# A change to a kernel

A Trainium2 kernel in raw Bass. Each change is traced through the code before it is run; then its result is given, and at the end why.

## The inputs

From the reference program:

~~~python
D_MODEL = 1024
BATCH = 1
SEQ = 512
DEPTH = 1
SSM_HEADS = 16
SSM_HEAD_DIM = 64
SSM_WIDTH = SSM_HEADS * SSM_HEAD_DIM
SSM_GROUPS = 2
SSM_STATE = 128
CONV_WIDTH = 4
CHUNK = 128
CONV_DIM = SSM_WIDTH + 2 * SSM_GROUPS * SSM_STATE
ATT_HEADS = 16
ATT_HEAD_DIM = 64
ATT_WIDTH = ATT_HEADS * ATT_HEAD_DIM
Q_BLOCK = 128
MIX_WIDTH = SSM_WIDTH + ATT_WIDTH
D_FF = 4 * D_MODEL
SPLITS = [SSM_WIDTH,
          SSM_WIDTH + CONV_DIM,
          SSM_WIDTH + CONV_DIM + SSM_HEADS,
          SSM_WIDTH + CONV_DIM + SSM_HEADS + ATT_WIDTH,
          SSM_WIDTH + CONV_DIM + SSM_HEADS + 2 * ATT_WIDTH,
          SSM_WIDTH + CONV_DIM + SSM_HEADS + 3 * ATT_WIDTH]
IN_COLS = SPLITS[-1] + ATT_HEADS
DEEPNORM_ALPHA = (2.0 * DEPTH) ** 0.25
DEEPNORM_BETA = (8.0 * DEPTH) ** -0.25
LN_EPS = 1e-5
RMS_EPS = 1e-5
HEAD_DIM = 64
N_Q_HEADS = 8
N_KV_HEADS = 2
Q_REP = N_Q_HEADS // N_KV_HEADS
ATTN_WIDTH = N_Q_HEADS * HEAD_DIM
KV_WIDTH = N_KV_HEADS * HEAD_DIM
WINDOW = 128
def setup_inputs(seed=0):
    out = dict(first_inputs(seed))
    for name, value in second_inputs(seed + 1).items():
        if name != "x":
            out[name + "_2"] = value
    return out
def setup_inputs(seed=0):
    import zlib
    import numpy as np
    out = dict(_drawn_inputs(seed))
    spreads = {}
    factors = {'conv_b': 6.241,
     'ln1_b': 2.981,
     'ln2_b': 3.117,
     'b_in_2': 3.012,
     'sinks_2': 50.595,
     'ln_v_g_2': 5.92,
     'ln_v_b_2': 25.869,
     'b_spatial_2': 4.199,
     'b_router_2': 3.664,
     'b_gate_2': 8.0,
     'b_up_2': 8.0,
     'b_down_2': 6.376,
     'ln2_b_2': 2.851,
     'b_out_2': 2.905}
    for name, (base, spread) in spreads.items():
        noise = np.random.default_rng([zlib.crc32(name.encode()), seed]).standard_normal(out[name].shape)
        drawn = base * np.exp(spread * noise) if base else spread * noise
        out[name] = __import__('jax').numpy.asarray(drawn.astype(out[name].dtype))
    for name, factor in factors.items():
        out[name] = (out[name] * factor).astype(out[name].dtype)
    return out
~~~

## The kernel

This version passes the check below. Parts that the changes do not touch are left out, as marked.

~~~python
from contextlib import ExitStack
import concourse.bass as bass
from concourse import mybir
F32 = mybir.dt.float32
BF16 = mybir.dt.bfloat16
I32 = mybir.dt.int32
U32 = mybir.dt.uint32
ALU = mybir.AluOpType
ACT = mybir.ActivationFunctionType
AX_X = mybir.AxisListType.X
P = 128
D = 1024
S = 512
T = S // P
KB = D // P
HALF = 512
# ... lines 17 to 30 left out
EXPERTS = 32
# ... lines 32 to 36 left out
CAP = 64
MAX_SLOTS = S * TOP_K // CAP + EXPERTS - 1
LIST = MAX_SLOTS + 1
MOST = S // CAP
NO_ROW = 4096.0
SLOT = 4096
RING = 4
# ... lines 44 to 78 left out
class Weights:
# ... lines 80 to 92 left out
    def view(self, key):
# ... lines 94 to 96 left out
        at = (n % RING) * SLOT
# ... lines 98 to 103 left out
    def load(self, sp, keys):
        for key in keys:
# ... lines 106 to 113 left out
            at = (n % RING) * SLOT
# ... lines 115 to 124 left out
    def step(ins):
        count[0] += 1
        ins.then_inc(sem, 1)
        eng.wait_ge(sem, count[0])
# ... lines 129 to 136 left out
def stage_prepare(nc, A, G):
    with ExitStack() as ctx:
        def sb(name, shape, dt=F32):
            return ctx.enter_context(nc.sbuf_tensor(name, shape, dt))
        sem = G.sem
# ... lines 142 to 153 left out
        ps = G.ps
# ... lines 155 to 164 left out
        def _(pool):
# ... lines 166 to 181 left out
            keep(G.tri, ALU.is_ge, 0, 1, -1, 0.0).then_inc(ident_ok, 1)
            keep(G.strict, ALU.is_gt, 0, 1, -1, 0.0).then_inc(ident_ok, 1)
            keep(G.late, ALU.is_ge, 0, 1, -1, NEG).then_inc(ident_ok, 1)
            keep(G.causal_bf, ALU.is_ge, 0, -1, 1, NEG).then_inc(ident_ok, 1)
            keep(G.before_bf, ALU.is_gt, 0, 1, -1, NEG).then_inc(ident_ok, 1)
            keep(halves, ALU.is_ge, 0, 1, -HEAD, 0.0).then_inc(consts, 1)
            pool.wait_ge(consts, 11)
            keep(halves, ALU.is_ge, HEAD - 1, -1, HEAD, 0.0).then_inc(ident_ok, 1)
# ... lines 190 to 193 left out
            for n, name in enumerate(("dt_bias", "f_bias", "a_log")):
                pool.dma_start(G.head_rows[:, 16 * n:16 * n + 16],
                               A[name][0:1, :].to_broadcast([P, 16])).then_inc(G.dtf_in, 16)
# ... lines 197 to 284 left out
def stage_streams(nc, A, G):
    with ExitStack() as ctx:
        def sb(name, shape, dt=F32):
            return ctx.enter_context(nc.sbuf_tensor(name, shape, dt))
        sem = G.sem
        ps = G.ps
# ... lines 291 to 318 left out
        G.stream_read, G.silu_done, G.gates_read, G.mod2_ok = f_read, acc_free, g_all, gstep
# ... lines 320 to 384 left out
        def _(pe):
# ... lines 386 to 413 left out
            def sums():
# ... lines 415 to 418 left out
                for t in range(T):
                    at = slice(t * P, (t + 1) * P)
# ... lines 421 to 526 left out
class Norm:
    def __init__(self, nc, ctx, G, name, gain, shift, rows=None):
        def sem(x):
            return G.sem(f"{name}_{x}")
        self.nc, self.G, self.gain, self.shift = nc, G, gain, shift
        self.u_ok, self.var_ok, self.root_ok = sem("u_ok"), sem("var_ok"), sem("root_ok")
        self.normed, self.step, self.gain_in = sem("normed"), sem("step"), sem("gain_in")
# ... lines 534 to 540 left out
    def load(self, eng):
        eng.dma_start(self.gb[:, 0, :], self.gain.to_broadcast([P, D])).then_inc(self.gain_in, 16)
        eng.dma_start(self.gb[:, 1, :], self.shift.to_broadcast([P, D])).then_inc(self.gain_in, 16)
    def moments(self, dve, t):
        nc, X = self.nc, self.G.X
# ... lines 546 to 556 left out
        nc, X = self.nc, self.G.X
# ... lines 558 to 562 left out
        nc, X = self.nc, self.G.X
# ... lines 564 to 569 left out
class OutProjection:
# ... lines 571 to 575 left out
        def sem(x):
            return G.sem(x)
        self.nc, self.A, self.G = nc, A, G
# ... lines 579 to 592 left out
        G = self.G
# ... lines 594 to 600 left out
        G = self.G
# ... lines 602 to 614 left out
    def squares(self, act, m, blocks):
        for b in blocks:
            i = KB * m + b
            if i >= 4:
                before = i - 4
                act.wait_ge(self.sq_added, (KB - 1) * (before // KB) + max(before % KB, 1))
# ... lines 621 to 625 left out
        nc, G, ln = self.nc, self.G, self.ln
# ... lines 627 to 640 left out
    def half(self, pe, t, h, k0, bank, depth, done):
        G = self.G
# ... lines 643 to 652 left out
    def att(self, pe, t, h, depth=range(KB)):
        self.half(pe, t, h, KB, self.ATT[t][h], depth, self.y_done)
# ... lines 655 to 661 left out
        G = self.G
# ... lines 663 to 670 left out
        nc, G = self.nc, self.G
# ... lines 672 to 692 left out
    def mean_square(self, dve, m):
        dve.wait_ge(self.ss_done, m + 1)
        self.nc.vector.tensor_scalar(self.rr[:, m, :], self.G.ps[:, self.SUM_BANK[m], 0:T], 1.0 / D, EPS, ALU.mult, ALU.add)\
# ... lines 696 to 701 left out
        nc, G, ln = self.nc, self.G, self.ln
# ... lines 703 to 743 left out
def stage_mixer(nc, A, G):
# ... lines 745 to 748 left out
    with ExitStack() as ctx:
        def sb(name, shape, dt=F32):
            return ctx.enter_context(nc.sbuf_tensor(name, shape, dt))
        sem = G.sem
        ps = G.ps
# ... lines 754 to 773 left out
        G.out = out
        block = G.block
        @block.sync
        def _(sp):
# ... lines 778 to 780 left out
            for j in range(PAIRS):
# ... lines 782 to 785 left out
                sp.dma_start(acsb, G.sums_dram[8 * g:8 * g + 8, c * P:(c + 1) * P].unsqueeze(0)
                             .to_broadcast([P, 8, P])).then_inc(acs_in, 16)
                if j:
                    sp.wait_ge(q["logits_read"], UNITS * j)
                sp.dma_start(nb[:], G.sums_dram[16 + 2 * j:18 + 2 * j, :].unsqueeze(0)
                             .to_broadcast([P, 2, S])).then_inc(nb_in, 16)
# ... lines 792 to 896 left out
        def _(pe):
# ... lines 898 to 919 left out
            def logits(U):
# ... lines 921 to 926 left out
                for a in range(2):
                    h = slice(HEAD * a, HEAD * a + HEAD)
# ... lines 929 to 951 left out
            def ssm_in(n):
                c, g = n // 2, n % 2
                at = slice(c * P, (c + 1) * P)
                if n >= 1:
                    pe.wait_ge(q["state_ready"], n)
                for b in range(4):
                    x = nc.tensor.transpose(ps[:, B_X, b * P:(b + 1) * P], G.xbcT[:, 4 * g + b, at], G.ident[:])
# ... lines 959 to 961 left out
                nc.tensor.transpose(ps[:, B_Y, 0:P], G.xbcT[:, 8 + g, at], G.ident[:])
                nc.tensor.matmul(ps[:, B_Y, P:2 * P], G.xbcT[:, 8 + g, at], G.xbcT[:, 10 + g, at],
# ... lines 964 to 1049 left out
        def _(dve):
# ... lines 1051 to 1082 left out
            def ssm_in(n):
                c, g = n // 2, n % 2
                heads = slice(16 * c + 8 * g, 16 * c + 8 * g + 8)
# ... lines 1086 to 1100 left out
            def ssm_out(n):
                c, g = n // 2, n % 2
                at = slice(c * P, (c + 1) * P)
                dve.wait_ge(q["y_done"], n + 1)
                for b in range(4):
                    x = nc.vector.scalar_tensor_tensor(out=ytmp[:, b, :], in0=G.xbcT[:, 4 * g + b, at],
# ... lines 1107 to 1110 left out
                z = G.mixT[:, 4 * g:4 * g + 4, at]
# ... lines 1112 to 1188 left out
def stage_ffn(nc, A, G):
    with ExitStack() as ctx:
        def sb(name, shape, dt=F32):
            return ctx.enter_context(nc.sbuf_tensor(name, shape, dt))
        sem = G.sem
        ps = G.ps
# ... lines 1195 to 1203 left out
        zeros, zeros_ok = sb("zeros", [P, D]), sem("zeros_ok")
# ... lines 1205 to 1224 left out
        def out_rows(t, h):
            return kept((("P2", "P3"), ("P4", "P5"))[t // 2][h])[:, t % 2, :]
        def bank(f, name, j):
            b = ps[:, seven.BANKS[name] + j, :]
            return b if f % 2 else b.rearrange("p (k n) -> p k n", k=2)
        @block.sync
        def _(sp):
            sp.wait_ge(out.y_done, T)
            ln.load(sp)
            G.W.upto(sp, G.W.index[("q2",)] + RING)
            sp.wait_ge(G.y_zeroed, 16 * (-(-(LIST - EXPERTS) * CAP // P)))
        @block.gpsimd
        def _(pool):
            pool.wait_ge(out.y_done, T)
            nc.gpsimd.memset(zeros[:], 0.0).then_inc(zeros_ok, 1)
        @block.scalar
        def _(act):
            act.wait_ge(zeros_ok, 1)
            for r in range(EXPERTS * CAP, LIST * CAP, P):
                n = min(P, LIST * CAP - r)
                act.dma_start(G.y_dram[r:r + n, :], zeros[0:n, :]).then_inc(G.y_zeroed, 16)
            for g in range(FG):
                for j in range(2):
                    act.wait_ge(seven.done, seven.product(2 * g, "P1", j))
                    nc.scalar.copy(result("C21", j), bank(2 * g, "P1", j)).then_inc(seven.p1_kept, 1)
                for name in seven.ORDER if g == 0 else ():
                    for j in range(2):
                        act.wait_ge(seven.done, seven.product(1, name, j))
                        nc.scalar.copy(kept(name)[:, j, :], bank(1, name, j)).then_inc(seven.kept_act, 1)
            def copy_x(t):
                act.wait_ge(turned, t + 1)
                for half in range(2 if t < T - 1 else 1):
                    nc.scalar.copy(G.hT[:, 4 * half:4 * half + 4, t * P:(t + 1) * P],
                                   ps[:, 2 * (t % 2) + half, :].rearrange("p (k n) -> p k n", n=P)).then_inc(h_ok, 1)
# ... lines 1259 to 1267 left out
        def _(pe):
# ... lines 1269 to 1298 left out
            def up_block(f, name, j, b):
                x, y = x_operand(f, seven.X_OF[name]), y_operand(f, seven.Y_OF[name])
                at = (2 * j + b) * P
                for k in range(4):
                    m = nc.tensor.matmul(bank(f, name, j)[:, b, :], y[:, k, at:at + P], x[:, k, :],
# ... lines 1304 to 1371 left out
        def _(dve):
# ... lines 1373 to 1441 left out
            def add(n):
                t, h = n // 2, n % 2
                y = out_rows(t, h)
# ... lines 1445 to 1457 left out
            for t in range(T):
                x, mv = G.X[:, t, :], ln.mv
                for h in range(2):
                    n = 2 * t + h
                    at = slice(h * HALF, (h + 1) * HALF)
                    add(n)
                    dve.wait_ge(dn_read, n + 1)
                    nc.vector.tensor_tensor(out_rows(t, h), out_rows(t, h), G.gate[:, 1, at], ALU.mult).then_inc(gated, 1)
                    dve.wait_ge(gated, 2 * t + h + 1)
                    nc.vector.scalar_tensor_tensor(out=x[:, at], in0=x[:, at], scalar=ALPHA, in1=out_rows(t, h),
                                                   op0=ALU.mult, op1=ALU.add).then_inc(summed, 1)
                    dve.wait_ge(summed, 2 * t + h + 1)
                    tail(nc.vector.bn_stats(ln.stats[:, t, h, :], x[:, at]))
# ... lines 1471 to 1481 left out
def stage_second(nc, A, G):
    NB = 2 * T
    with ExitStack() as ctx:
        def sb(name, shape, dt=F32):
            return ctx.enter_context(nc.sbuf_tensor(name, shape, dt))
        sem = G.sem
        ps = G.ps
# ... lines 1489 to 1506 left out
        b_out = sb("b_out_row", [P, D])
# ... lines 1508 to 1513 left out
        iota_i = sb("iota_int", [P, P], I32)
        tok_i = sb("token_int", [P, T], I32)
        place_i = sb("rank_of_place_int", [P, EXPERTS], I32)
# ... lines 1517 to 1519 left out
        def _(sp):
            w = [(sinks[:], A["sinks_2"][0:1, :].to_broadcast([P, Q_HEADS])),
                 (tb[:], A["b_in_2"][0:1, 640:1792].to_broadcast([P, 1152])),
                 (wsp[:], A["w_spatial_2"][0].rearrange("g t s -> t g s")),
                 (bsp_rows[:], A["b_spatial_2"][0]),
                 (lnr[:, 0, :], A["ln_v_g_2"][0:1, :].to_broadcast([P, HALF])),
                 (lnr[:, 1, :], A["ln_v_b_2"][0:1, :].to_broadcast([P, HALF])),
                 (b_out[:], A["b_out_2"][0:1, :].to_broadcast([P, D]))]
# ... lines 1528 to 1532 left out
            sp.dma_start(G.b_router[:], A["b_router_2"][0:1, :].to_broadcast([P, EXPERTS])).then_inc(G.router_in, 16)
            for t in range(T):
                sp.wait_ge(ln.ready, t + 1)
                for half in range(2):
                    sp.dma_start(G.h_dram[2 * t * P:2 * (t + 1) * P, :].rearrange("(p a) (n j) -> p a n j", a=2, n=2)[:, half],
                                 G.X[:, t, :].rearrange("p (n a j) -> p a n j", a=2, n=2)[:, half]).then_inc(G.h_out, 16)
        @block.gpsimd
        def _(pool):
            nc.gpsimd.tensor_copy(window[:, 0:P], G.before_bf[:]).then_inc(window_ok, 1)
            nc.gpsimd.tensor_copy(window[:, P:], G.causal_bf[:]).then_inc(window_ok, 1)
            nc.gpsimd.iota(iota_i[:], pattern=[[1, P]], base=0, channel_multiplier=0).then_inc(q["iota_ok"], 1)
            nc.gpsimd.iota(tok_i[:], pattern=[[P, T]], base=0, channel_multiplier=1).then_inc(q["iota_ok"], 1)
            nc.gpsimd.iota(place_i[:, 0:FIXED], pattern=[[1, FIXED]], base=EXPERTS - FIXED, channel_multiplier=0)\
                .then_inc(q["iota_ok"], 1)
            rounds = (EXPERTS - FIXED) // PERIOD
            for n, b in enumerate(LONG_FIRST):
                nc.gpsimd.iota(place_i[:, FIXED + b::PERIOD], pattern=[[1, rounds]], base=n * rounds, channel_multiplier=0)\
# ... lines 1550 to 1563 left out
        def _(act):
# ... lines 1565 to 1594 left out
            def copy_x(t):
                act.wait_ge(q["turned"], t + 1)
                for half in range(2 if t < T - 1 else 1):
                    nc.scalar.copy(G.hT[:, 4 * half:4 * half + 4, t * P:(t + 1) * P],
                                   ps[:, 4 + half, :].rearrange("p (k n) -> p k n", n=P)).then_inc(q["h_ok"], 1)
# ... lines 1600 to 1608 left out
        def _(pe):
# ... lines 1610 to 1645 left out
            def logits(n):
# ... lines 1647 to 1649 left out
                r = slice(HEAD * kv, HEAD * kv + HEAD)
# ... lines 1651 to 1669 left out
            def values(n):
# ... lines 1671 to 1674 left out
                for h in range(4):
                    out = ps[HEAD * (h % 2):HEAD * (h % 2) + HEAD, 6, (h // 2) * P:(h // 2 + 1) * P]
                    first = 0 if blk else 1
                    for b in range(first, 2):
                        m = nc.tensor.matmul(out, vt[:, blk - 1 + b, HEAD * kv:HEAD * kv + HEAD], pT[:, h, b, :],
                                             start=(b == first), stop=(b == 1))
# ... lines 1681 to 1737 left out
            def router(t):
# ... lines 1739 to 1741 left out
                for k in range(KB):
                    m = nc.tensor.matmul(ps[:, 6 + t % 2, 0:EXPERTS], G.hT[:, k, t * P:(t + 1) * P], G.w_router[:, k, :],
# ... lines 1744 to 1759 left out
        def _(dve):
            table = chain(dve, q["table_ok"])
            dve.wait_ge(q["iota_ok"], 3 + PERIOD)
            nc.vector.tensor_copy(G.place[:], place_i[0:EXPERTS, :])
            table(nc.vector.tensor_copy(G.iota[:], iota_i[:]))
            table(nc.vector.tensor_copy(G.tok[:], tok_i[:]))
            nc.vector.tensor_scalar(G.tok2[:], G.tok[:], 2.0, -NO_ROW, ALU.mult, ALU.add)
            nc.vector.tensor_copy(G.rank[:, 0:CAP], G.iota[:, 0:CAP])
            nc.vector.tensor_copy(G.rank[:, CAP:], G.iota[:, 0:CAP])
            nc.vector.tensor_scalar(G.steps[:], G.iota[:, 1:MOST], float(CAP), None, ALU.mult)
# ... lines 1770 to 1834 left out
            for n in range(NB):
# ... lines 1836 to 1846 left out
                first = 0 if n // 2 else 1
                if n:
                    dve.wait_ge(q["pv_done"], n)
                for h in range(2):
                    x = nc.vector.tensor_copy(pT[:, 2 * h:2 * h + 2, first:, :],
                                              ps[:, 4 + h, :].rearrange("p (h b n) -> p h b n", b=2, n=P)[:, :, first:, :])
# ... lines 1853 to 1888 left out
            def choose(t):
                dve.wait_ge(q["rl_done"], t + 1)
                nc.vector.tensor_tensor(G.logits[:, t, :], ps[:, 6 + t % 2, 0:EXPERTS], G.b_router[:], ALU.add)\
# ... lines 1892 to 1911 left out
def stage_route(nc, A, G):
    TK = T * TOP_K
    E = EXPERTS
    ctx = G.stage
    def sb(name, shape, dt=F32):
        return ctx.enter_context(nc.sbuf_tensor(name, shape, dt))
    sem = G.sem
    ps = G.ps
    X = G.experts
    top, idx, neg = G.top, G.top_at, G.neg_top
    iota, rank, steps, tok, tok2, place = G.iota, G.rank, G.steps, G.tok, G.tok2, G.place
# ... lines 1923 to 1933 left out
    col = sb("choice_col", [P, TK])
    rowf = sb("choice_rowf", [P, TK])
    kept, final = sb("choice_kept_back", [P, TK]), sb("final_slot", [P, 1])
    colhot = sb("col_onehot", [P, TK, P])
# ... lines 1938 to 1943 stand in the diff
    n_col, k_col, r_col, p_col, u_col = (sb(x, [E, 1]) for x in (
        "slots_col", "key_col", "rank_col", "place_col", "upto_col"))
    M = X.place_onehot
    diag = sb("place_diag", [E, E])
    tab = sb("upto_and_order", [E, 2, E])
    before = sb("slots_before", [E, E])
    Z = sb("slot_places", [E, LIST])
    upto = sb("upto_row", [P, 2, E])
    sef = sb("slot_expertf", [P, LIST])
    new = sb("slot_new", [P, LIST])
# ... lines 1954 to 1959 left out
    G.list_ok = list_ok
    share_ok, share_turned, tables_ok = (sem("rt_" + x) for x in ("share_ok", "share_turned", "gate_matrix_T_ok"))
    G.share_T_ok = tables_ok
    G.bias_sum = sem("rt_bias_sum")
# ... lines 1964 to 1969 left out
    def _(pool):
# ... lines 1971 to 1975 left out
        nc.gpsimd.indirect_dma_start(X.xg[:], None, G.h_dram[:, :], bass.IndirectOffsetOnAxis(X.ids[:, 0:1], 0),
                                     bounds_check=2 * S - 1, oob_is_err=False)\
# ... lines 1978 to 1989 left out
    def _(pe):
# ... lines 1991 to 2011 left out
        nc.tensor.matmul(ps[:, 6, 2 * E:3 * E], one, before[:], start=True, stop=True).then_inc(hop, 1)
        pe.wait_ge(Z_ok, 1)
        nc.tensor.matmul(ps[:, 7, 4 * E:4 * E + LIST], one, Z[:], start=True, stop=True).then_inc(hop, 1)
# ... lines 2015 to 2018 left out
        for c in range(TK):
            pe.wait_ge(q["hot_ok"], c // 8 + 1)
            x = nc.tensor.matmul(ps[:, 3, 0:2 * LIST], colhot[:, c, :],
                                 slothot[:, c].rearrange("p a s -> p (a s)"), start=(c == 0), stop=(c == TK - 1))
        x.then_inc(q["list_done"], 1)
        X.turn_bias(pe, ps, 0)
    @block.vector
    def _(dve):
# ... lines 2027 to 2033 stand in the diff
        dve.wait_ge(X.limit_ok, 1)
        step(nc.vector.tensor_copy(idxf[:], idx[:, :, 0:TOP_K]))
        step(nc.vector.tensor_tensor(oh[:], bc_mid(iota[:, 0:E], TK), bc_last(idxf[:].rearrange("p t k -> p (t k)"), E),
                                     ALU.is_equal))
# ... lines 2038 to 2049 left out
        eye, numbers, own = G.ident[0:E, 0:E], iota[0:E, 0:E], tok[0:E, 0:1]
        nc.vector.scalar_tensor_tensor(out=key[:], in0=nrow[0:E, :], scalar=float(E), in1=numbers, op0=ALU.mult,
# ... lines 2052 to 2059 left out
        step(nc.vector.tensor_scalar(M[:], place[:], r_col[:, 0:1], None, ALU.is_equal))
# ... lines 2061 to 2063 left out
        nc.vector.tensor_scalar(tab[:, 0, :], numbers, p_col[:, 0:1], n_col[:, 0:1], ALU.is_ge, ALU.mult)
# ... lines 2065 to 2071 left out
        nc.vector.tensor_scalar(before[:], ps[0:E, 6, 0:E], p_col[:, 0:1], n_col[:, 0:1], ALU.is_gt, ALU.mult)\
# ... lines 2073 to 2078 left out
        nc.vector.tensor_scalar(Z[:], iota[0:E, 0:LIST], u_col[:, 0:1], None, ALU.is_ge).then_inc(Z_ok, 1)
        step(nc.vector.tensor_tensor(cmpp[:], bc_last(sel[:], MOST - 1), bc_mid(steps[:], TK), ALU.is_ge))
        step(nc.vector.tensor_reduce(over[:], cmpp[:], AX_X, ALU.add))
        nc.vector.scalar_tensor_tensor(out=col[:], in0=over[:], scalar=-float(CAP), in1=sel[:], op0=ALU.mult, op1=ALU.add)
# ... lines 2083 to 2087 left out
        for h in range(2):
            at = slice(8 * h, 8 * h + 8)
            nc.vector.tensor_tensor(colhot[:, at, :], bc_mid(rank[:], 8), bc_last(col[:, at], P), ALU.is_equal)
            step(nc.vector.tensor_tensor(slothot[:, at, 0, :], bc_mid(iota[:, 0:LIST], 8), bc_last(sl[:, at], LIST),
                                         ALU.is_equal))
            step(nc.vector.tensor_tensor(slothot[:, at, 1, :], slothot[:, at, 0, :], bc_last(choice_gates[:, at], LIST),
                                         ALU.mult))
            x = slothot[:, at, 0, :].rearrange("p (t k) s -> p t k s", k=TOP_K)
# ... lines 2096 to 2098 left out
        nc.vector.scalar_tensor_tensor(out=rowf[:], in0=sl[:], scalar=float(CAP), in1=col[:], op0=ALU.mult, op1=ALU.add)
        step(nc.vector.tensor_scalar(final[:], upto[:, 0, E - 1:E], -2.0, None, ALU.add))
        step(nc.vector.tensor_scalar(kept[:], sl[:], final[:, 0:1], float(2 * LIST * CAP), ALU.is_ge, ALU.mult))
        step(nc.vector.tensor_tensor(rowf[:], rowf[:], kept[:], ALU.add))
        nc.vector.tensor_scalar(G.choice_row[:], rowf[:], float(MAX_SLOTS * CAP), None, ALU.min)
# ... lines 2104 to 2107 left out
        dve.wait_ge(hop, 4)
        step(nc.vector.tensor_scalar(sef[:], ps[:, 7, 4 * E:4 * E + LIST], float(E - 1), None, ALU.min))
        nc.vector.tensor_scalar(G.slot_bias[:], sef[:], 2.0 * KB, None, ALU.mult)
        nc.vector.tensor_scalar(G.slot_need[:], sef[:], 16.0, 16.0, ALU.mult, ALU.add)
# ... lines 2112 to 2117 stand in the diff
        for quarter in range(4):
            token_half, row_half = quarter // 2, quarter % 2
            x = nc.vector.tensor_scalar(G.slot_tokens[32 * quarter:32 * quarter + 32, :],
                                        ps[32 * token_half:32 * token_half + 32, 3, 0:LIST], NO_ROW + row_half,
                                        X.limit[32 * token_half:32 * token_half + 32, 0:1], ALU.add, ALU.min)
        x.then_inc(list_ok, 1)
def paired_rows(src, j):
    half = src[:, (j // 2) * 2 * P:(j // 2 + 1) * 2 * P]
    return half.rearrange("p (n k) -> p k n", k=2)[:, j % 2, :]
class Experts:
# ... lines 2128 to 2130 left out
    def __init__(self, nc, ctx, A, G):
        self.nc, self.A = nc, A
        self.ring = ctx.enter_context(nc.sbuf_tensor("expert_ring", [P, self.MATS + 1, KB, D], F32))
        self.bias_T = ctx.enter_context(nc.sbuf_tensor("expert_bias_T", [P, EXPERTS * 2 * KB], F32))
        self.b_down = ctx.enter_context(nc.sbuf_tensor("b_down_rows", [EXPERTS, D], F32))
        self.place_onehot = ctx.enter_context(nc.sbuf_tensor("place_onehot", [EXPERTS, EXPERTS], F32))
        self.b_rows = G.hT[0:EXPERTS, 0:4, :].rearrange("p (m k) s -> p m (k s)", m=2)
# ... lines 2138 to 2143 stand in the diff
        self.down_rows_in = ctx.enter_context(nc.semaphore("down_bias_rows_in"))
        self.share_T = ctx.enter_context(nc.sbuf_tensor("gate_matrix_T", [EXPERTS, S], F32))
        self.landed = [[ctx.enter_context(nc.semaphore(f"expert_landed{m}_{c}")) for c in range(self.PARTS)]
                       for m in range(self.MATS)]
    def load(self, sp, m, c, e, place=None):
        w = self.A[("w_gate_2", "w_up_2", "w_down_2")[m]][0]
        k0, nk = c * KB // self.PARTS, KB // self.PARTS
        if m < 2:
            src = w[bass.ds(e, 1), :, :].rearrange("a (p k) n -> p (a k) n", k=KB)[:, k0:k0 + nk, :]
        else:
            src = w[bass.ds(e, 1), k0 * P:(k0 + nk) * P, :].rearrange("a (p k) n -> p (a k) n", p=P)
# ... lines 2155 to 2160 left out
    def turn_bias(self, pe, ps, m):
        pe.wait_ge(self.rows_in[m], 16)
        for k in range(KB):
            rows = paired_rows(self.b_rows[:, m, (k % 2) * HALF:(k % 2 + 1) * HALF], k // 2)
            x = self.nc.tensor.matmul(ps[:, self.B_BIAS, (m * KB + k) * EXPERTS:(m * KB + k + 1) * EXPERTS],
# ... lines 2166 to 2171 left out
def stage_experts(nc, A, G):
    X = G.experts
    PARTS = X.PARTS
    ctx = G.stage
    def sb(name, shape, dt=F32):
        return ctx.enter_context(nc.sbuf_tensor(name, shape, dt))
    sem = G.sem
    ps = G.ps
    xg, ids = X.xg, X.ids
    xTg = sb("slot_xT_gate", [P, KB, CAP])
    x_now = G.hT[:, 2, :].rearrange("p (k c) -> p k c", c=CAP)
    gate_tok, up_tok, y = G.late_tiles[0:3]
    gt, up, sg = (x.rearrange("p (k c) -> p k c", c=CAP) for x in G.late_tiles[3:6])
    hT = G.late_tiles[6].rearrange("p (j n) -> p j n", n=P)
    xTu = G.late_tiles[7].rearrange("p (k c) -> p k c", c=CAP)
    tick = sb("tick", [1, 4])
    names = ("tick_ok ids_ok x_turned xg_ok xu_ok g_copied u_copied g_turned u_turned g_biased g_clamped sg_ok gated "
             "u_biased u_clamped hT_ok bias_added "
# ... lines 2190 to 2195 stand in the diff
    away, final_at = sb("tile_starts", [P, T]), sb("final_token_at", [P, 2, T])
    away_ok, at_ok, hot_ok, summed, merged = (sem("ex_" + x) for x in (
        "tile_starts_ok", "final_token_ok", "final_hot_ok", "tile_summed", "tile_merged"))
    SUMS = (4, 2, 6, 0)
# ... lines 2200 to 2210 left out
    lower, higher = slice(0, CAP), slice(CAP, P)
    block = G.block
    def loop(eng, body, ending=None):
        last = eng.value_load(G.last_slot[0:1, 0:1], min_val=EXPERTS - 1, max_val=MAX_SLOTS - 1)
# ... lines 2215 to 2220 left out
    def need(eng, i):
        src = G.slot_need[0:1, i:i + 1] if isinstance(i, int) else G.slot_need[0:1, bass.ds(i, 1)]
        return eng.value_load(src, min_val=16, max_val=16 * EXPERTS)
    @block.sync
    def _(sp):
# ... lines 2226 to 2229 left out
        for p in range(1, EXPERTS):
            end = sp.value_load(G.end_slot[0:1, p - 1:p], min_val=p, max_val=MAX_SLOTS)
            e = sp.value_load(G.order[0:1, p:p + 1], min_val=0, max_val=EXPERTS - 1)
            turns = [1, 2]
            if p + 1 < EXPERTS:
                following = sp.value_load(G.order[0:1, p + 1:p + 2], min_val=0, max_val=EXPERTS - 1)
# ... lines 2236 to 2244 left out
        for a, name in enumerate(("ln2_g_2", "ln2_b_2")):
            sp.dma_start(gain_shift[:, a, :], A[name][0:1, :].to_broadcast([P, D])).then_inc(q["gain_in"], 16)
# ... lines 2247 to 2251 left out
    def _(pool):
        def hold(i):
            if not (isinstance(i, int) and i == 0):
                pool.wait_ge(held, i)
            nc.gpsimd.tensor_tensor(tick[:, 1:2], tick[:, 0:1], tick[:, 0:1], ALU.add).then_inc(held, 1)
        def gather(i):
            at = slice(i, i + 1) if isinstance(i, int) else bass.ds(i, 1)
            nc.gpsimd.tensor_copy(ids[:], G.slot_tokens[:, at]).then_inc(q["ids_ok"], 1)
            pool.wait_ge(q["ids_ok"], i + 1)
            hold(i)
            nc.gpsimd.indirect_dma_start(xg[:], None, G.h_dram[:, :], bass.IndirectOffsetOnAxis(ids[:, 0:1], 0),
                                         bounds_check=2 * S - 1, oob_is_err=False)\
                .then_inc(G.xg_in, 16)
# ... lines 2265 to 2270 stand in the diff
        nc.gpsimd.memset(tick[:, 3:4], 0.0).then_inc(q["ids_ok"], 1)
        pool.wait_ge(q["x_turned"], 1)
        gather(1)
        last = loop(pool, body)
        before = pool.value_load(G.last_slot[0:1, 1:2], min_val=EXPERTS - 2, max_val=MAX_SLOTS - 2)
# ... lines 2276 to 2282 stand in the diff
            if n == KB:
                pool.wait_ge(q["g_done"], last + 1)
                nc.gpsimd.tensor_tensor(tick[:, 2:3], tick[:, 0:1], tick[:, 0:1], ALU.add).then_inc(q["stored"], 1)
                pool.wait_ge(q["stored"], 2)
            nc.gpsimd.indirect_dma_start(plain(n), None, G.y_dram[:, :],
                                         bass.IndirectOffsetOnAxis(G.choice_row[:, n:n + 1], 0)).then_inc(row_in[n], 16)
    @block.scalar
    def _(act):
# ... lines 2291 to 2299 left out
        def gate_copy(i):
            act.wait_ge(q["g_done"], i + 1)
            if not (isinstance(i, int) and i == 0):
                act.wait_ge(q["g_turned"], i)
            nc.scalar.copy(side_by_side(gate_tok), paired(ps[:, B_G, :])).then_inc(q["g_copied"], 1)
        def up_copy(i):
            act.wait_ge(q["u_done"], i + 1)
            if not (isinstance(i, int) and i == 0):
                act.wait_ge(q["u_turned"], i)
            nc.scalar.copy(side_by_side(up_tok), paired(ps[:, B_U, :])).then_inc(q["u_copied"], 1)
# ... lines 2310 to 2320 stand in the diff
            landed = need(act, i)
            flat_ring = X.ring[:].rearrange("p m k n -> p (m k n)")
            size = KB * D // PARTS
            for c in range(PARTS):
                act.wait_ge(X.landed[0][c], landed)
                nc.scalar.copy(flat_ring[:, c * size:(c + 1) * size], flat_ring[:, bass.ds(source + c * size, size)])\
                    .then_inc(moved[c], 1)
        def body(i, first):
# ... lines 2329 to 2336 stand in the diff
        act.wait_ge(q["bias_turned"], 1)
        nc.scalar.copy(X.bias_T[:].rearrange("p (e q) -> p q e", q=2 * KB),
                       ps[:, X.B_BIAS, :].rearrange("p (q e) -> p q e", e=EXPERTS)).then_inc(q["bias_ok"], 1)
        x_for_gate(0)
# ... lines 2341 to 2347 left out
        nc.scalar.activation(tick[:, 3:4], tick[:, 0:1], ACT.Sqrt).then_inc(q["root_ok"], 1)
# ... lines 2349 to 2352 left out
    def _(pe):
# ... lines 2354 to 2357 left out
        def turn_gate(i):
            pe.wait_ge(q["g_copied"], i + 1)
            if not (isinstance(i, int) and i == 0):
                pe.wait_ge(q["g_biased"], i)
            turn(gate_tok, B_GT, "g_turned")
        def turn_up(i):
            pe.wait_ge(q["u_copied"], i + 1)
            if not (isinstance(i, int) and i == 0):
                pe.wait_ge(q["u_biased"], i)
            turn(up_tok, B_UT, "u_turned")
        def product(rows, bank, m, parts, landed, slot=None):
            for c in parts:
# ... lines 2370 to 2373 left out
                for k in range(c * KB // PARTS, (c + 1) * KB // PARTS):
                    for h in range(2):
                        x = nc.tensor.matmul(ps[h * CAP:(h + 1) * CAP, bank, :], rows(k), X.ring[:, m, k, h * HALF:(h + 1) * HALF],
                                             start=(k == 0), stop=(k == KB - 1))
                x.then_inc(used[m][c], 1)
        def down(i, landed, free):
            pe.wait_ge(q["hT_ok"], i + 1)
            if isinstance(i, int) and i == 0:
                pe.wait_ge(q["bias_ok"], 1)
            if free:
                pe.wait_ge(q["y_ok"], i)
            product(lambda k: hT[:, k % 4, (k // 4) * CAP:(k // 4 + 1) * CAP], B_D, 2, range(PARTS), landed)
        def body(i, first):
            zero = isinstance(i, int) and i == 0
            now = need(pe, i)
            before = None if zero else need(pe, i - 1)
# ... lines 2390 to 2396 left out
            if not zero:
                down(i - 1, before, not first)
# ... lines 2399 to 2411 left out
        def from_slot(t, rows_from, hot, start, stop):
            for h in range(2):
                rows = slice(h * CAP, (h + 1) * CAP)
# ... lines 2415 to 2426 left out
        pe.wait_ge(q["y_ok"], last)
# ... lines 2428 to 2433 left out
        pe.wait_ge(q["y_ok"], last + 1)
# ... lines 2435 to 2441 left out
    def _(dve):
        def columns(i, which):
            src = G.slot_bias[0:1, i:i + 1] if isinstance(i, int) else G.slot_bias[0:1, bass.ds(i, 1)]
            at = dve.value_load(src, min_val=0, max_val=(EXPERTS - 1) * 2 * KB)
            return X.bias_T[:, bass.ds(at + which * KB, KB)].unsqueeze(2).to_broadcast([P, KB, CAP])
        def turn_x(i):
            dve.wait_ge(G.xg_in, i * 16 + 16)
            if not (isinstance(i, int) and i == 0):
                dve.wait_ge(q["xu_ok"], i)
            for token_half in range(2):
                rows = slice(CAP * token_half, CAP * token_half + CAP)
                cols = slice(CAP // 2 * token_half, CAP // 2 * token_half + CAP // 2)
                for n in range(2):
                    x = nc.vector.transpose(x_now[CAP * n:CAP * n + CAP, :, cols],
                                            xg[rows, 256 * n:256 * n + 256].rearrange("p (c k) -> p k c", k=KB))
            x.then_inc(q["x_turned"], 1)
        def turned_product(bank):
            return ps[:, bank, :].rearrange("p (k c) -> p k c", c=CAP)
# ... lines 2460 to 2467 left out
        def hidden(i):
# ... lines 2469 to 2475 left out
            if not (isinstance(i, int) and i == 0):
                dve.wait_ge(q["d_done"], i)
            nc.vector.scalar_tensor_tensor(out=hT.rearrange("p j (h c) -> p (j h) c", c=CAP), in0=up, scalar=1.0,
                                           in1=gt, op0=ALU.add, op1=ALU.mult).then_inc(q["hT_ok"], 1)
# ... lines 2480 to 2486 stand in the diff
            dve.wait_ge(G.bias_sum, t + 1)
            x = G.X[:, t, :].rearrange("p (h n) -> p h n", h=2)
            b = BIAS_BANKS[t]
            nc.vector.scalar_tensor_tensor(out=x, in0=x, scalar=ALPHA, in1=ps[:, b:b + 2, :], op0=ALU.mult, op1=ALU.add)\
                .then_inc(q["bias_added"], 1)
        def body(i, first):
            turn_x(i + 1)
            hidden(i - 1)
            result(i - 1, first)
# ... lines 2496 to 2503 left out
        nc.vector.tensor_scalar(away[:], G.iota[:, 0:T], -float(P), None, ALU.mult).then_inc(away_ok, 1)
# ... lines 2505 to 2510 left out
        for m in range(2):
            nc.vector.tensor_scalar(final_at[:, m, :], away[:], G.slot_place[:, bass.ds(last - m, 1)], None, ALU.add)\
                .then_inc(at_ok, 1)
        for m in range(2):
            dve.wait_ge(at_ok, m + 1)
            nc.vector.tensor_tensor(final_hot[m].rearrange("p (t n) -> p t n", n=P), bc_mid(G.iota[:], T),
                                    bc_last(final_at[:, m, :], P), ALU.is_equal).then_inc(hot_ok, 1)
        step = chain(dve, q["step"])
# ... lines 2519 to 2546 left out
def make_shared(nc, ctx, A):
    def sb(name, shape, dt=F32):
        return ctx.enter_context(nc.sbuf_tensor(name, shape, dt))
    def sem(name):
        return ctx.enter_context(nc.semaphore(name))
    G = Shared()
    G.ps = ctx.enter_context(nc.psum_tensor("banks", [P, 8, HALF], F32))
    G.ident, G.tri, G.strict, G.ones, G.late = (sb(x, [P, P]) for x in ("ident", "tri", "strict", "ones", "late"))
    G.ident_bf, G.causal_bf, G.before_bf = (sb(x, [P, P], BF16) for x in ("ident_bf", "causal_bf", "before_bf"))
    G.pcol = sb("param_cols", [P, P])
    G.mod2 = sb("mod2_cols", [P, 2 * KB])
    G.c_act = sb("c_act", [P, KB])
    G.hT = sb("hT", [P, KB, S])
    G.sums_dram = nc.dram_tensor("running_sums", [32, S], F32)
    G.h_dram = nc.dram_tensor("h_halves", [2 * S, HALF], F32)
    G.y_dram = nc.dram_tensor("expert_rows", [LIST * CAP, D], F32)
    G.h_out, G.y_out, G.y_zeroed = sem("h_out"), sem("y_out"), sem("y_zeroed")
    G.sums_out, G.decays_ok, G.dtf_in = sem("sums_out"), sem("decays_ok"), sem("dtf_in")
    G.gate_bias_in, G.xg_in = sem("gate_bias_in"), sem("xg_in")
    G.router_in = sem("router_in")
# ... lines 2567 to 2569 left out
        G.stage = ctx
        G.block = ctx.enter_context(nc.Block())
# ... lines 2572 to 2575 left out
        G.block = ctx.enter_context(nc.Block())
# ... lines 2577 to 2580 left out
def run_stage(nc, A, G, stage, last=False):
    with ExitStack() as ctx:
        made = []
        def sem(name):
            made.append(ctx.enter_context(nc.semaphore(name)))
            return made[-1]
        G.sem = sem
# ... lines 2588 to 2594 left out
def build(nc, A):
    with ExitStack() as ctx:
        G = make_shared(nc, ctx, A)
        def sbc(c, name, shape, dt=F32):
            return c.enter_context(nc.sbuf_tensor(name, shape, dt))
        with ExitStack() as first:
            G.W = Weights(nc, first, A)
            with ExitStack() as gates:
                G.gate = sbc(gates, "gates", [P, 2, D])
# ... lines 2604 to 2614 left out
                G.X = ctx.enter_context(nc.sbuf_tensor("X", [P, T, D], F32, side="right"))
                run_stage(nc, A, G, stage_streams_to_ffn)
            G.w_router = ctx.enter_context(nc.sbuf_tensor("w_router", [P, KB, EXPERTS], F32, side="right"))
            G.b_router = ctx.enter_context(nc.sbuf_tensor("b_router", [P, EXPERTS], F32, side="right"))
            G.logits = ctx.enter_context(nc.sbuf_tensor("router_logits", [P, T, EXPERTS], F32, side="right"))
            G.top = ctx.enter_context(nc.sbuf_tensor("top8", [P, T, 8], F32, side="right"))
            G.top_at = ctx.enter_context(nc.sbuf_tensor("top8_index", [P, T, 8], U32, side="right"))
            G.iota, G.rank, G.steps, G.tok, G.tok2, G.place = (
                ctx.enter_context(nc.sbuf_tensor("route_" + name, shape, F32, side="right"))
                for name, shape in (("iota", [P, P]), ("rank", [P, P]), ("steps", [P, MOST - 1]), ("tok", [P, T]),
                                    ("tok2", [P, T]), ("place", [EXPERTS, EXPERTS])))
            G.neg_top = ctx.enter_context(nc.sbuf_tensor("neg_top", [P, T], F32, side="right"))
            run_stage(nc, A, G, stage_second)
        G.gates = sbc(ctx, "choice_gates", [P, T, TOP_K])
        G.choice_row = sbc(ctx, "choice_row", [P, T * TOP_K], I32)
        G.slot_tokens = sbc(ctx, "slot_tokens", [P, LIST], I32)
        G.slot_bias = sbc(ctx, "slot_bias_at", [P, LIST], I32)
        G.slot_need = sbc(ctx, "slot_need", [P, LIST], I32)
        G.end_slot = sbc(ctx, "end_slot", [P, EXPERTS], I32)
        G.slot_gates = sbc(ctx, "slot_gates", [P, LIST])
        G.slot_place = sbc(ctx, "slot_token_place", [P, LIST])
        G.order = sbc(ctx, "expert_order", [P, EXPERTS], I32)
        G.slot_source = sbc(ctx, "slot_source", [P, LIST], I32)
        G.last_slot = sbc(ctx, "last_slot", [P, 2], I32)
# ... lines 2639 to 2646 left out
_OUTS = [((1, S, D), 'float32')]
# ... lines 2648 to 2665 left out
~~~

## The check

Each version is built for the chip and then run in the instruction-level simulator with its race detector on. The run must end, and the outputs must be finite and agree with the reference within bounds. A version can fail by a data race, a semaphore race, a deadlock, NaN or inf, wrong values, a read of memory that it has not written, or a refusal by the build. The simulator fills memory that was never written with NaN and refuses most reads of bytes that still belong to an earlier tile. The race detector takes semaphore waits and drains, with what follows from them, as order. Queue order serves between TensorE's matmuls and transposes, except in the row-tile case below; on another engine it does not order a compute instruction's write after an earlier compute instruction's read, whatever the distance. It also counts as data races, when nothing orders them, two engines on one PSUM bank and 32-partition quadrant, reads included; two matmuls from different row tiles of one tiling mode into one bank and quadrant; and two Pool instructions in which different Q7 cores both read or both write the same 16 partitions, the cores being counted from each operand's start partition. A wait on an engine's compute instruction covers its earlier compute instructions. Most reads of SBUF or PSUM bytes last written under another tensor's name are refused, padding included.

## Change 1, to the kernel above

~~~diff
--- before.py
+++ after.py
@@ -1938,6 +1938,7 @@
     slothot = sb("slot_token_gate", [P, TK, 2, LIST])
     G.late_tiles = [colhot[:, 4 * n:4 * n + 4, :].rearrange("p a s -> p (a s)") for n in range(4)]
     G.late_tiles += [slothot[:, 4 * n:4 * n + 4].rearrange("p a b s -> p (a b s)") for n in range(4)]
+    base, skipped = sb("slot_rows_plain", [P, LIST]), sb("slot_rows_skipped", [P, LIST])
     nrow = sb("slots_row", [P, E])
     key = sb("order_key", [E, E])
     sq = sb("order_square", [E, E])
@@ -2027,7 +2028,14 @@
         step = chain(dve, q["step"])
         nc.vector.memset(X.xg[:], 0.0).then_inc(X.xg_clear, 1)
         nc.vector.memset(new[:, 0:1], 0.0)
+        nc.vector.memset(X.skip[:], 4.0 * NO_ROW)
         step(nc.vector.memset(X.limit[:], 2.0 * NO_ROW))
+        for half in range(2):
+            nc.vector.memset(X.skip[CAP * half:CAP * half + 1, :], 0.0)
+        step(nc.vector.tensor_scalar(X.row_base[:, 1:2], tok[:, 0:1], float(CAP), 1.0 - P, ALU.is_ge, ALU.mult))
+        step(nc.vector.scalar_tensor_tensor(out=X.row_base[:, 0:1], in0=tok[:, 0:1], scalar=2.0, in1=X.row_base[:, 1:2],
+                                            op0=ALU.mult, op1=ALU.add))
+        nc.vector.tensor_scalar(base[:], iota[:, 0:LIST], float(P), X.row_base[:, 0:1], ALU.mult, ALU.add)
         for quarter in range(4):
             x = nc.vector.memset(X.limit[32 * quarter:32 * quarter + 1, :], 2.0 * S - 1.0)
         x.then_inc(X.limit_ok, 1)
@@ -2112,6 +2120,8 @@
         step(nc.vector.tensor_tensor(new[:, 1:], sef[:, 1:], sef[:, 0:LIST - 1], ALU.subtract))
         nc.vector.tensor_scalar(G.slot_source[:], new[:], float(3 * KB * D), None, ALU.mult)
         dve.wait_ge(q["list_done"], 1)
+        step(nc.vector.tensor_scalar(skipped[:], ps[:, 3, 0:LIST], 0.0, X.skip[:, 0:1], ALU.is_equal, ALU.mult))
+        nc.vector.tensor_tensor(X.out_rows[:], skipped[:], base[:], ALU.add)
         nc.vector.tensor_copy(G.slot_gates[:], ps[:, 3, LIST:2 * LIST])
         nc.vector.tensor_scalar(G.slot_place[:], ps[:, 3, 0:LIST], NO_ROW, 0.5, ALU.add, ALU.mult)\
             .then_inc(place_list_ok, 1)
@@ -2138,6 +2148,10 @@
         self.rows_in = [ctx.enter_context(nc.semaphore(f"{x}_bias_rows_in")) for x in ("gate", "up")]
         self.xg = ctx.enter_context(nc.sbuf_tensor("slot_x", [P, HALF], F32))
         self.limit = ctx.enter_context(nc.sbuf_tensor("row_limit", [P, 1], F32))
+        self.skip = ctx.enter_context(nc.sbuf_tensor("row_skip", [P, 1], F32))
+        self.row_base = ctx.enter_context(nc.sbuf_tensor("slot_row_base", [P, 2], F32))
+        self.out_rows = ctx.enter_context(nc.sbuf_tensor("slot_out_rows", [P, LIST], I32))
+        self.out_ids = ctx.enter_context(nc.sbuf_tensor("slot_out_ids", [P, 1], I32))
         self.limit_ok = ctx.enter_context(nc.semaphore("row_limit_ok"))
         self.xg_clear = ctx.enter_context(nc.semaphore("slot_x_clear"))
         self.ids = ctx.enter_context(nc.sbuf_tensor("slot_ids", [P, 1], I32))
@@ -2190,6 +2204,8 @@
              "y_ok stored bias_turned bias_ok gain_in var_ok root_ok centred scaled step out_done").split()
     q = {x: sem("ex_" + x) for x in names}
     held = sem("ex_held")
+    out_ids_ok = sem("ex_out_ids_ok")
+    y_halves = G.y_dram[:, :].rearrange("r (h n) -> (r h) n", h=2)
     row_in = [sem(f"ex_row_in{c}") for c in range(T * TOP_K)]
     final_hot = [G.hT[:, m, :] for m in range(2)]
     y_last = gate_tok
@@ -2265,6 +2281,14 @@
         def body(i, first):
             pool.wait_ge(q["x_turned"], i + 1)
             gather(i + 1)
+            store(i - 1)
+        def store(i):
+            at = slice(i, i + 1) if isinstance(i, int) else bass.ds(i, 1)
+            nc.gpsimd.tensor_copy(X.out_ids[:], X.out_rows[:, at]).then_inc(out_ids_ok, 1)
+            pool.wait_ge(out_ids_ok, i + 1)
+            pool.wait_ge(q["y_ok"], i + 1)
+            nc.gpsimd.indirect_dma_start(y_halves, bass.IndirectOffsetOnAxis(X.out_ids[:, 0:1], 0), y, None,
+                                         bounds_check=2 * LIST * CAP - 1, oob_is_err=False).then_inc(G.y_out, 16)
         nc.gpsimd.memset(tick[:, 0:2], 0.0).then_inc(q["tick_ok"], 1)
         pool.wait_ge(q["tick_ok"], 1)
         nc.gpsimd.memset(tick[:, 2:3], 0.0).then_inc(held, 1)
@@ -2276,7 +2300,7 @@
         pool.wait_ge(G.xg_in, last * 16 + 32)
         for c in range(PARTS):
             pool.wait_ge(moved[c], last)
-        pool.wait_ge(G.y_out, before * 32)
+        pool.wait_ge(G.y_out, before * 16 + 16)
         nc.gpsimd.tensor_tensor(tick[:, 2:3], tick[:, 0:1], tick[:, 0:1], ALU.add).then_inc(q["stored"], 1)
         pool.wait_ge(q["stored"], 1)
         for n in range(T * TOP_K):
@@ -2310,11 +2334,6 @@
         def sigmoid(i):
             act.wait_ge(q["g_clamped"], i + 1)
             nc.scalar.activation(sg, gt, ACT.Sigmoid, scale=1.702).then_inc(q["sg_ok"], 1)
-        def store(i):
-            act.wait_ge(q["y_ok"], i + 1)
-            for h in range(2):
-                act.dma_start(G.y_dram[bass.ds(i * CAP, CAP), h * HALF:(h + 1) * HALF],
-                              y[h * CAP:(h + 1) * CAP, :]).then_inc(G.y_out, 16)
         def move_gate(i):
             at = G.slot_source[0:1, i:i + 1] if isinstance(i, int) else G.slot_source[0:1, bass.ds(i, 1)]
             source = act.value_load(at, min_val=0, max_val=3 * KB * D)
@@ -2329,8 +2348,6 @@
             gate_copy(i)
             x_for_gate(i + 1)
             move_gate(i + 1)
-            if not (isinstance(i, int) and i == 0):
-                store(i - 1)
             sigmoid(i)
             up_copy(i)
             x_for_up(i + 1)
@@ -2480,7 +2497,7 @@
         def result(i, first, to=y):
             dve.wait_ge(q["d_done"], i + 1)
             if not first and to is y:
-                dve.wait_ge(G.y_out, i * 32)
+                dve.wait_ge(G.y_out, i * 16)
             at = slice(i, i + 1) if isinstance(i, int) else bass.ds(i, 1)
             nc.vector.tensor_scalar(to, ps[:, B_D, :], G.slot_gates[:, at], None, ALU.mult).then_inc(q["y_ok"], 1)
         def add_bias(t):
~~~

### Trace

1. The diff, hunk by hunk.
   - Route allocations: `base`, `skipped`, [P, LIST] F32. EXPERTS = 32 and CAP = 64. Their width is LIST = MAX_SLOTS + 1 with MAX_SLOTS = 512·TOP_K/64 + 31; 16 choice columns over T = 4 give TOP_K = 4, so MAX_SLOTS = 63, LIST = 64.
   - Vector start of the route: memsets of `X.skip`, two ops on `X.row_base`, `base`.
   - Vector end of the route: `skipped` from PSUM bank 3, `X.out_rows` as I32.
   - `Experts.__init__`: four small SBUF tensors.
   - Experts stage: semaphore `out_ids_ok`, view `y_halves`, [2·64·64, 512] = [8192, 512].
   - Pool: `store(i - 1)` in `body`, an indirect scatter, `G.y_out` += 16.
   - Pool ending: wait `before * 16 + 16` in place of `before * 32`.
   - ScalarE: `store` and its call removed.
   - Vector `result`: wait `i * 16` in place of `i * 32`.

2. Space. Per partition: `base` and `skipped` 256 B each, `out_rows` 256 B, and 4 + 8 + 4 B. Growth is under 1 KiB and the total cannot be formed from the printed lines.

3. The new memsets. `X.skip` gets 4·4096 = 16384 on all partitions, then 0.0 on partitions 0 and 64. The first is followed on Vector by `step(memset(X.limit))`, whose increment is waited for. A wait on an engine's compute instruction covers its earlier compute instructions, so the write to `skip` is ordered before the one-partition memsets. `CAP * half` is 0 and 64, legal starts. The two one-partition memsets are covered by the following `step`.

4. `row_base`. Column 1 is (tok ≥ 64)·(1 − 128) = −127 for p ≥ 64, else 0, with `tok[:, 0]` = p from the iota with channel multiplier 1. Column 0 is 2p + column 1: p for token row p < 64 gives 2p; p = 64 gives 128 − 127 = 1; p = 127 gives 127. So row half h, row r maps to 2r + h. In `y_halves`, slot i row r half h is 2(64i + r) + h = 128i + 2r + h. `base` = iota·128 + `row_base[:, 0:1]`, which agrees. `step` waits separate both reads of `row_base`. `iota` and `tok` come from the second stage; `G.tok` and `G.iota` are outer tensors, written under those names, and `oh` reads `iota` likewise.

5. The layout of y. The removed store sent `y[h * CAP:(h + 1) * CAP, :]` to columns h·512. The product writes `ps[h * CAP:(h + 1) * CAP, bank, :]` for weight half h. Partition 64h + r therefore holds row r, half h, and matches step 4.

6. What `skipped` means. Bank 3 columns 0:LIST hold the sum over choices of `colhot` times `slothot`, per row-partition and slot. The output's partition comes from `colhot`, width P, with `rank[:, 0:CAP]` and `rank[:, CAP:]` both iota 0..63, so partitions p and p + 64 match the same row. The slothot value is presumably rewritten in the omitted 2096 to 2098 lines. The later uses decode it: `slot_place = (ps + NO_ROW) * 0.5`, and `slot_tokens = min(ps + NO_ROW + row_half, limit)`. `tok2` = 2·tok − 4096. So a filled place holds 2·token − 4096, from −4096 to −3074, never 0, and an empty place holds exactly 0. `skipped` = (ps == 0)·skip is 16384 for empty rows and 0 for filled, and 0 for row 0 of each slot. All values are exact in fp32.

7. Out-of-range ids: 16384 + at most 8191 = 24575 is above `bounds_check` = 8191, so it is skipped with `oob_is_err=False`. Filled: the maximum is 128·63 + 127 = 8191, in range. Could skipped rows of `y_dram` be read later? The final gather reads `G.choice_row` rows, the place of each choice: sl·64 + col, all filled places. Choices of the last two slots are moved by `kept` = 2·LIST·CAP and clamped to `MAX_SLOTS * CAP` = 4032, the first row of slot 63. That slot is written by the zero pass: `range(EXPERTS * CAP, LIST * CAP, P)` covers rows 2048 to 4095. So 4032 is zero unless slot 63 is stored. `last` ≤ MAX_SLOTS − 1 = 62, so it is not.

8. The PSUM read. `dve.wait_ge(q["list_done"], 1)` precedes it. The matmul finished bank 3; `X.turn_bias` afterwards writes `B_BIAS`, whose number is not printed. Previous Vector reads of bank 3 at this point exist already (`slot_gates`), so PE's bank cannot be 3 in the same window. The operand mix: PSUM input, scalar immediate 0.0, pointer scalar `X.skip[:, 0:1]` F32; both scalars are F32. The form immediate-then-pointer occurs in passing ops such as the `slot_tokens` one. `out_rows` is I32 from fp32 inputs on `tensor_tensor`: values are integers. `base` was written far earlier on Vector, with many `step` waits between, so the read is ordered. `skipped` is stepped.

9. Who publishes `out_rows` to Pool? Its write has no increment of its own, but `place_list_ok` and `list_ok` follow later on Vector, and a wait on an instruction covers earlier ones. Pool must wait `list_ok` before the first `X.ids` from `slot_tokens`; line 1971 to 1975 are left out, but Pool's `gather` reads `G.slot_tokens`, and `list_ok` follows its last quarter. So that same wait covers `out_rows`.

10. The zero-id question: would `store(-1)` run? `body(i, first)` on Pool calls `store(i - 1)` without the `i == 0` guard that ScalarE had. Pool runs `gather(1)` by hand before `loop(pool, body)`, as ScalarE's `x_for_gate(0)` does before its body. In ScalarE, body(0) is reached in some way, guarded. Vector `body` is `turn_x(i + 1); hidden(i - 1); result(i - 1, first)` with no guard, so `loop` starts at i = 1 and body(0) is called explicitly on engines that need it. Pool has `gather(1)` standing for body 0. So store(0) occurs at i = 1.

11. Counts. At body i, stores 0..i−1 have been issued. `out_ids_ok` +1 each: wait i + 1 for store(i). `loop` goes to `last`: Vector's body(last) gives result(last − 1), and the tail does `last` through `y_last`. PE's `pe.wait_ge(q["y_ok"], last)` then `last + 1` agrees. Slot kept out of DRAM: both last slots, since `final` = upto − 2 and `final_hot` has two members. So is result(last − 1) in the loop, and is it stored?

12. Old accounting: ScalarE body stored i − 1, and the ending waited `before * 32`, with `before` = `last_slot[1]`, range EXPERTS − 2 to MAX_SLOTS − 2, that is last − 1. So before·32 means stores 0..last − 2, thus the loop ran i = 1..last − 1, and slots last − 1 and last remain. `turn_x(i + 1)` reaches `last` there, and Pool's `xg_in` wait of last·16 + 32 is (last + 1) gathers plus the early one. The last figure needs checking: gathers 0..last would give last·16 + 16, not +32.

13. Correction to step 12. `xg_in` = last·16 + 32 is last + 2 gathers, 0..last + 1, so Pool's `loop(pool, body)` without an `ending` runs i = 1..last, while engines given an `ending` treat the final trip apart. Pool then makes stores 0..last − 1, which is 16·last = `before * 16 + 16`. The wait agrees. The extra store of slot last − 1 goes to rows that the `kept` shift removes from the gather, so it alters no value. Its `y_ok` ≥ last comes from the result into `y`, which PE's `wait_ge(q["y_ok"], last)` also expects.

14. Deadlock. Pool body(i): wait `x_turned` i + 1, gather(i + 1), store(i − 1) waits `y_ok` i. Vector body(i): turn_x(i + 1) waits that gather, then result(i − 1) waits `y_out` (i − 1)·16 from store(i − 2), issued in Pool's previous trip. For i = 1, `first` skips the wait; for i = 2, 16 comes from store(0). No cycle. Store(i) is issued only after `y_out` ≥ 16i, so one store is in flight and the count is unambiguous.

15. The removed ScalarE wait on `y_ok` i stood before `sigmoid(i)`. That activation still waits `g_clamped` i + 1 before overwriting `sg`. Whether the clamp follows `hidden(i - 1)` is in omitted lines, though clamping into `gt` must follow the earlier read of `gt` by `hidden`.

16. `out_ids` is one buffer. Does anything hold its rewrite behind the previous scatter's use? Trip 2: Pool waits `x_turned` 3, gathers 3, then `tensor_copy(X.out_ids[:], ...)` for slot 1, and only afterwards waits `y_ok` 2. Scatter 0, issued in trip 1, takes its offsets from `X.out_ids`. Its completion is `y_out` 16, awaited by Vector's result(1), whose `y_ok` 2 comes after the copy on Pool. `x_turned` 3 comes from turn_x(2) in Vector body(1), before result(0), hence before scatter 0 was issued. `out_ids_ok` and `ids_ok` cover Pool compute instructions, not a DMA's completion. A middle trip, i = 20: the copy for slot 19 needs scatter 18 done, `y_out` 304; the waits reach only `x_turned` 21, made before `y_ok` 19.

17. By contrast `ids` is safe: the copy for gather(i + 1) follows `x_turned` i + 1, and turn_x(i) waited for gather(i)'s `xg_in`. The Trainium skill's DMA page places descriptor generation for Pool DMAs on the Q7 cores, and gives the completion semaphore as the author's ordering for DMA. It does not say when offsets are read. If they count as the DMA's reads, the write in step 16 is unordered; if they belong to the issuing Pool instruction, the intervening `ids_ok` wait orders it.

18. Weighing. Values, counts, bounds and space show no fault. The exposed access is the `X.out_ids` rewrite against the previous scatter's offset read, with no completion wait between. It would be met in trip 2 on every schedule if the read is attributed to the DMA. The forecast is a data race, with real doubt left by that attribution.

Verdict before the run: it fails with a data race (chance of passing: 45 in 100).

### Result

The version failed with a data race.

~~~text
RaceCondition: Single-core race (core 0)
WRITE(slot_out_ids) without proper synchronization with prior op READ(slot_out_ids) that updates y_out to 16, but this WRITE only waited on y_out >= 0.
Prior Instruction I-9987 :  PL DMACopy out=[dt.float32@expert_rows_set:[[512, 8192], [1, 512]]] in=[dt.float32@col_onehot_set+1024:[[2048, 128], [1, 512]], dt.int32@slot_out_ids_set:[[1, 128], [1, 1]], R[Pool_val_8191_9985]] queue=qPoolDynamic mode=Copy oob_is_err=False cce_op=AluOpType.bypass single_packet=False ant_dge_precooked=False  update:S[y_out]+=16
Current Instruction I-10009 :  PL TensorCopy out=[dt.int32@slot_out_ids_set:[[1, 128], [1, 1]]] in=[dt.int32@slot_out_rows_set:R[Pool_tmp_10014][[64, 128], [1, 1]]]  update:S[ex_out_ids_ok]++1
~~~

## Trying a fix

Step 16 found this fault. The WRITE is I-10009, the `X.out_ids` copy, which waited on y_out >= 0; the READ is scatter I-9987, whose completion takes y_out to 16. Taking the `y_ok` wait before the copy brings in Vector's wait for that completion.

~~~diff
--- before.py
+++ after.py
@@ -2285,7 +2285,7 @@
         def store(i):
             at = slice(i, i + 1) if isinstance(i, int) else bass.ds(i, 1)
+            pool.wait_ge(q["y_ok"], i + 1)
             nc.gpsimd.tensor_copy(X.out_ids[:], X.out_rows[:, at]).then_inc(out_ids_ok, 1)
             pool.wait_ge(out_ids_ok, i + 1)
-            pool.wait_ge(q["y_ok"], i + 1)
             nc.gpsimd.indirect_dma_start(y_halves, bass.IndirectOffsetOnAxis(X.out_ids[:, 0:1], 0), y, None,
                                          bounds_check=2 * LIST * CAP - 1, oob_is_err=False).then_inc(G.y_out, 16)
~~~

For i of at least 1, `y_ok` i + 1 follows Vector's wait for `y_out` 16i, so scatter i - 1 has finished reading `X.out_ids` before the copy. Both waits already stood before the scatter, so no count, space or deadlock cycle changes. The left-out loop must set `first` only for result(0). A fault hidden behind the first one, such as in the ending, is the remaining doubt. Chance of passing: 84 in 100.

The patched version passed the check.

The run confirms that the reordered waits satisfy the race detector and that values, counts and the ending hold; the patched version was not run on a chip. The patch cures the fault and adds no wait. It gives up only the refill of `X.out_ids` while `y_ok` is still pending. The forecast's condition on `first` rests on the left-out loop lines. `ids` needs no mending, since `turn_x` waits for `G.xg_in`.

## Why change 1 failed

The deciding rule comes from the race message: an indirect DMA's read of its offsets lasts until its completion semaphore. Before the change the stores of `y` used no offset buffer, because ScalarE's `store` addressed `G.y_dram` directly by `i * CAP`. Whether a chip would be harmed is unclear: the Trainium skill's DMA page has Q7 cores build the descriptors and says to wait on the completion semaphore.

The trace in hindsight. The forecast was right, and step 16 decided it; its counts hold. The result settles step 17's doubt for the race detector: it counts the offset read as the DMA's, and the intervening `ids_ok` wait does not order it.

Step 12's "thus the loop ran i = 1..last − 1" fits the trips in which ScalarE stored, but it is false for Pool, whose loop reaches `last`. Step 13 corrects this, and its ending wait of `before * 16 + 16` passed unchanged in the patched version.

Steps 6, 9 and 15 lean on left-out lines, and step 8's bank argument is a guess. The patched version's pass bears out their conclusions on values and order, as well as the space and the bounds.

To carry over. When an indirect DMA, gather or scatter, takes its offsets from a buffer that is reused, check that the next write to that buffer comes after a wait implying the completion of the DMA that last read it; the same wait placed after the write does not protect it.
